# A change to a kernel

A Trainium2 kernel in raw Bass. Each change is traced through the code before it is run; then its result is given, and at the end why.

## The inputs

From the reference program:

~~~python
D_MODEL = 1024
BATCH = 1
SEQ = 256
DEPTH = 2
GDN_HEADS = 4
GDN_DK = 128
GDN_DV = 128
CONV_WIDTH = 4
GDN_CHUNK = 64
ATT_HEADS = 4
ATT_DH = 128
IDX_HEADS = 4
IDX_DH = 64
TOPK_MAX = 256
Q_BLOCK = 128
GLA_HEADS = 4
GLA_DK = D_MODEL // 2 // GLA_HEADS
GLA_DV = D_MODEL // GLA_HEADS
GLA_RANK = 16
GLA_TAU = 16.0
GLA_CHUNK = 64
N_GROUPS = 4
EXPERTS_PER_GROUP = 8
N_EXPERTS = N_GROUPS * EXPERTS_PER_GROUP
TOP_K_EXPERTS = 2
D_EXPERT = 512
MOE_BLOCK = 128
ROPE_THETA = 10000.0
EPS = 1e-6
GDN_QK = GDN_HEADS * GDN_DK
GDN_V = GDN_HEADS * GDN_DV
ATT_W = ATT_HEADS * ATT_DH
EVEN_SPLITS = [GDN_QK, GDN_QK, GDN_V, GDN_V, GDN_HEADS, GDN_HEADS,
               ATT_W, ATT_W, ATT_W, IDX_HEADS * IDX_DH, IDX_DH, IDX_HEADS]
EVEN_IN = int(sum(EVEN_SPLITS))
EVEN_MIX = GDN_V + ATT_W
ODD_SPLITS = [GLA_HEADS * GLA_DK, GLA_HEADS * GLA_DK, GLA_HEADS * GLA_DV,
              GLA_HEADS * GLA_DV, GLA_RANK]
ODD_IN = int(sum(ODD_SPLITS))
ODD_MIX = GLA_HEADS * GLA_DV
def setup_inputs(seed=0):
    out = dict(first_inputs(seed))
    for name, value in second_inputs(seed + 1).items():
        if name != "x":
            out[name + "_2"] = value
    return out
def setup_inputs(seed=0):
    import zlib
    import numpy as np
    out = dict(_drawn_inputs(seed))
    spreads = {}
    factors = {'norm_mix': 2.814,
     'gdn_dt_bias': 8.0,
     'gdn_out_norm': 6.363,
     'gla_b_gate2': 3.718,
     'gla_out_norm': 8.0,
     'router_group_b': 8.0,
     'router_exp_b': 5.638,
     'b_gate_2': 8.0,
     'b_forget_2': 64.0,
     'mla_q_norm_2': 8.0,
     'mla_kv_norm_2': 8.0,
     'conv_b_2': 5.904,
     'conv_ln_g_2': 7.117,
     'conv_ln_b_2': 8.0,
     'b_router_group_2': 8.0,
     'b_router_expert_2': 7.271}
    for name, (base, spread) in spreads.items():
        noise = np.random.default_rng([zlib.crc32(name.encode()), seed]).standard_normal(out[name].shape)
        drawn = base * np.exp(spread * noise) if base else spread * noise
        out[name] = jnp.asarray(drawn.astype(out[name].dtype))
    for name, factor in factors.items():
        out[name] = (out[name] * factor).astype(out[name].dtype)
    return out
~~~

## The kernel

This version passes the check below. Parts that the changes do not touch are left out, as marked.

~~~python
from contextlib import ExitStack
import concourse.bass as bass
import concourse.mybir as mybir
import numpy as np
ALU = mybir.AluOpType
ACT = mybir.ActivationFunctionType
F32 = mybir.dt.float32
I32 = mybir.dt.int32
U32 = mybir.dt.uint32
AX = mybir.AxisListType
P = 128
D = 1024
# ... lines 13 to 16 left out
CH = 64
# ... lines 18 to 23 left out
NR = 6
SLOT = 4096
ALPHA = 4.0 ** 0.25
TAU = 16.0
NEG = -3.0e38
# ... lines 29 to 35 left out
def constant_columns():
# ... lines 37 to 40 left out
    causal = np.where(keys[None, :] <= q[:, None], 0.0, NEG)
# ... lines 42 to 59 left out
    c = {
        "ident": np.eye(P),
        "ones": np.ones((P, P)),
        "cum64": (same & upper) * 1.0,
# ... lines 64 to 73 left out
        "causal": causal.reshape(NT, P, S).transpose(1, 0, 2),
# ... lines 75 to 121 left out
class Engine:
# ... lines 123 to 128 left out
    def skip(self, name, n=1):
        base, k = self.seen.setdefault(name, (0, 0))
        self.seen[name] = (base, k + n)
    def due(self, name, n=1):
        if self.loops:
            assert name in self.loops[-1][0] or n == 0, f"{name} in a loop"
        self.skip(name, n)
        return self.value(name)
# ... lines 137 to 154 left out
logits_ready max_ready exp_ready probs_ready turned turned_read attn_ready attn_read
# ... lines 156 to 160 left out
weights_pre weights_sum weights_ready spread_ready spread_root scale_ready rows_ready rows_read
router_ready router_read router_turned route_pre route_exp route_done tokens_turned tokens_ready ranks_ready place_ready
starts_ready slots_ready sorted_done sorted_even sorted_odd gathered xg_ready silu_ready hid_ready hid_turned hidT_ready results_ready gated_ready gated_turned gatedT_ready sum_done
# ... lines 164 to 168 left out
def build(nc, a, vec_at, vec_w, dense_at, out):
    ctx = ExitStack()
    with ctx:
        slab_words = NR * SLOT + vec_w + 2 * KD * S + 2 * S + 18517
        slab = ctx.enter_context(nc.sbuf_tensor("slab", [P, slab_words], F32))
        psum = ctx.enter_context(nc.psum_tensor("psum", [P, 8, 512], F32))
        sems = {n: ctx.enter_context(nc.semaphore(n)) for n in SIGNALS}
# ... lines 176 to 180 left out
        def view(at, *dims):
            n = int(np.prod(dims))
            assert 0 <= at and at + n <= slab_words, (at, dims, slab_words)
            v = slab[:, at:at + n]
            if len(dims) == 2:
                v = v.rearrange("p (a b) -> p a b", a=dims[0])
            if len(dims) == 3:
                v = v.rearrange("p (a b c) -> p a b c", a=dims[0], b=dims[1])
            return v
        ring = view(0, NR, SLOT)
        VEC = NR * SLOT
        vec = view(VEC, vec_w)
        XO = VEC + vec_w
# ... lines 194 to 200 left out
        def v(name, *dims):
            at, n = vec_at[name]
            return view(VEC + at, *(dims or (n,)))
        ident, ones = v("ident"), v("ones")
# ... lines 205 to 219 left out
        mm = nc.tensor.matmul
# ... lines 221 to 228 left out
        def dense_fills(name, first=0, last=None):
            at, widths = dense_at[name]
            return [(wd[at + j], widths[j]) for j in range(first, len(widths) if last is None else last)]
# ... lines 232 to 250 left out
        def _(sp):
            early = max(sum(vec_at[n]) for n in EARLY)
# ... lines 253 to 311 left out
        def accumulate(out_ap, pairs):
            for n, (lhs, rhs) in enumerate(pairs):
                ins = mm(out_ap, lhs, rhs, start=(n == 0), stop=(n == len(pairs) - 1), skip_group_check=True)
# ... lines 315 to 329 left out
        def pe_features(u, s, src, c0, first=None, width=512):
            b = u.bank()
            for j in range(2):
                for k in range(KD):
# ... lines 334 to 336 left out
                    ins = mm(psum[:, b, S * j:S * j + S], narrow(s, width)[:, k, c0 + P * j:c0 + P * j + P], src[:, k, :],
                             start=(k == 0), stop=(k == KD - 1), skip_group_check=True)
# ... lines 339 to 357 left out
        def pe_square_sum(q, sq, bank, mean=False):
            for k in range(KD):
                if k % 2 == 0:
                    q.e.wait_ge(sems["sq_ready"], q.due("sq_ready"))
                if mean:
                    mm(psum[:, bank + 1, 0:S], ones, xT[:, k, :], start=(k == 0), stop=(k == KD - 1), skip_group_check=True)
                ins = mm(psum[:, bank, 0:S], ones, sq[:, k, :], start=(k == 0), stop=(k == KD - 1), skip_group_check=True)
# ... lines 365 to 370 left out
        def dve_norm(q, gain, dst, done):
            q.e.wait_ge(sems["root_ready"], q.due("root_ready"))
            q.skip("moment_ready")
# ... lines 374 to 382 left out
        def pe_ada_rows(q, bank):
            s = slot(q)
            for r in range(KD // 4):
                for g in range(4):
                    k = 4 * r + g
                    ins = mm(psum[32 * g:32 * g + 32, bank, :], silc[:, k:k + 1].broadcast_to([P, 32]), sl(s, KD)[:, k, :],
                             start=(r == 0), stop=(r == KD // 4 - 1), skip_group_check=True)
# ... lines 390 to 406 left out
        def pe_ada(q, steps, b):
            for _ in range(steps):
# ... lines 409 to 418 left out
        def act_ada(q, steps, b):
            for _ in range(steps):
# ... lines 421 to 428 left out
        def dve_ada(q, l, steps, first, last):
            q.e.wait_ge(sems["ada_read"], q.due("ada_read", steps))
            V.tensor_tensor(modc[:, first:last], mod_raw[:, l, first:last], v(f"ada_b{l}")[:, first:last], ALU.add).then_inc(sems["dve_step"], 1)
# ... lines 432 to 467 left out
        def pe_turn_tokens(q, m, b, turn_banks, rbank):
# ... lines 469 to 472 left out
            for k in (2 * b, 2 * b + 1):
                for t in range(NT):
                    ins = nc.tensor.transpose(psum[:, turn_banks[b], S * t + P * (k % 2):S * t + P * (k % 2) + P],
                                              xT[:, k, P * t:P * t + P], ident)
            ins.then_inc(sems["tokens_turned"], 1)
            for k in (2 * b, 2 * b + 1):
                ins = mm(psum[0:NG + E, rbank, 0:S], w[:, k, :], xT[:, k, :], start=(k == 0), stop=(k == KD - 1),
                         skip_group_check=True)
            if b == 3:
                ins.then_inc(sems["router_ready"], 1)
                q.e.wait_ge(sems["router_read"], q.due("router_read"))
                for t in range(NT):
                    ins = nc.tensor.transpose(psum[:, rbank, S + 40 * t:S + 40 * t + NG + E],
                                              raw[0:NG + E, P * t:P * t + P], ident[0:NG + E, 0:NG + E])
# ... lines 487 to 492 left out
        def dve_token_scales(q, m):
# ... lines 494 to 511 left out
            ins.then_inc(sems["scale_ready"], 1)
            q.e.wait_ge(sems["scale_ready"], q.due("scale_ready"))
        def act_token_scales(q, m, turn_banks, rbank):
            q.skip("x_ready", 4)
# ... lines 516 to 518 left out
            A.activation(raw[0:NG + E, :], psum[0:NG + E, rbank, 0:S], ACT.Copy).then_inc(sems["router_read"], 1)
            q.e.wait_ge(sems["spread_ready"], q.due("spread_ready"))
            A.activation(power, power, ACT.Sqrt, bias=EPS6 if m < 2 else EPS5).then_inc(sems["spread_root"], 1)
            q.e.wait_ge(sems["scale_ready"], q.due("scale_ready"))
# ... lines 523 to 528 left out
            ins.then_inc(sems["tokens_ready"], 1)
        def pe_out(q, m, src, early, late, out_banks, turn_banks, weights_at):
            w = [slot(q), slot(q)]
            for part in (early, late):
                if part is late:
                    q.e.wait_ge(sems["mix_ready"], q.due("mix_ready"))
                for n, b in enumerate(out_banks):
                    for j in range(2):
                        c0 = P * (2 * (n % 2) + j)
                        for k in part:
                            ins = mm(psum[:, b, S * j:S * j + S], sl(w[n // 2], KD)[:, k, c0:c0 + P], src[:, k, :],
                                     start=(part is early and j == 0 and k == early[0]),
                                     stop=(part is late and j == 1 and k == late[-1]), skip_group_check=True)
# ... lines 542 to 568 left out
        class Attention:
# ... lines 570 to 599 left out
            def pe_turn(self, q):
                turned = banks(self.turn, 3, H, 3, P)
                for t in range(NT):
                    q.e.wait_ge(sems["probs_ready"], q.due("probs_ready"))
                    for j in range(H):
                        for kt in range(t + 1):
                            ins = nc.tensor.transpose(turned[:, j, t + kt, :], self.lg[:, t, j, P * kt:P * kt + P], ident)
                ins.then_inc(sems["turned"], 1)
            def act_turned(self, q):
                q.e.wait_ge(sems["turned"], q.due("turned"))
                A.activation(self.pT, banks(self.turn, 3, H, 3, P), ACT.Copy).then_inc(sems["turned_read"], 1)
            def pe_values(self, q, v_of, out_of):
                q.e.wait_ge(sems["turned_read"], q.due("turned_read"))
                for j in range(H):
                    h = self.order[j]
                    o = out_of(h)
                    mm(o, v_of(h, 0), self.pT[:, j, 0:2, :].rearrange("p a b -> p (a b)"), start=True, stop=False,
                       skip_group_check=True)
                    ins = mm(o[:, P:S], v_of(h, 1), self.pT[:, j, 2, :], start=False, stop=True, skip_group_check=True)
# ... lines 619 to 785 left out
        def dve_keep(q, t):
# ... lines 787 to 796 left out
            causal = v("causal", NT, S)[:, t, :]
            ins = V.scalar_tensor_tensor(out=work, in0=score, scalar=(H * 64.0) ** -0.5, in1=causal,
# ... lines 799 to 808 left out
            return V.tensor_tensor(keep[:, t, :], keep[:, t, :], causal, ALU.add)
# ... lines 810 to 898 left out
        def pe_decay(q):
            q.e.wait_ge(sems["gate_pre"], q.due("gate_pre", 2))
            for t in range(NT):
                g = gl_[:, t * H:t * H + H]
                mm(psum[:, 6, t * H:t * H + H], v("cum64"), g, start=True, stop=True)
                mm(psum[:, 6, TH + t * H:TH + t * H + H], v("all64"), g, start=True, stop=True)
            for h in range(H):
                for t in range(NT):
                    ins = mm(banks(4, 2, H, S)[:, h, P * t:P * t + P],
                             gl_[:, t * H + h:t * H + h + 1].broadcast_to([P, P]), v("cum64"), start=True, stop=True)
# ... lines 909 to 932 left out
        def dve_scales(q):
            q.e.wait_ge(sems["decay_ready"], q.due("decay_ready"))
            V.tensor_tensor(decT, decT, over(v("cum64"), TH), ALU.mult)
# ... lines 936 to 940 left out
        def pe_qk(q):
            q.e.wait_ge(sems["qkn_ready"], q.due("qkn_ready"))
            q.e.wait_ge(sems["decay_ready"], q.due("decay_ready"))
            for t in range(NT):
                for h in range(H):
# ... lines 946 to 949 left out
                    nc.tensor.transpose(psum[:, 4 + t, P * h:P * h + P], k, ident)
                    ins = nc.tensor.transpose(psum[:, 6 + t, P * h:P * h + P], cv[:, 2 * H + h, c], ident)
# ... lines 952 to 988 left out
        def pe_inverse(q):
            q.e.wait_ge(sems["mats_ready"], q.due("mats_ready"))
            for j in range(TH):
                ins = nc.tensor.transpose(psum[:, j // H, P * (j % H):P * (j % H) + P], decN[:, j, :], ident)
# ... lines 993 to 1031 left out
            for j in range(TH):
                ins = nc.tensor.transpose(psum[:, j // H, P * (j % H):P * (j % H) + P], kv[:, j, 0:P], ident)
# ... lines 1034 to 1036 left out
        def dve_inverse(q):
# ... lines 1038 to 1045 left out
            V.tensor_tensor(Pt, over(ident, TH), Lt, ALU.subtract).then_inc(sems["tri_read"], 1)
# ... lines 1047 to 1070 left out
        def pe_delta_scan(q):
            q.e.wait_ge(sems["state_ready"], q.due("state_ready"))
            for c in range(NCH):
# ... lines 1074 to 1082 left out
                for h in range(H):
                    o = banks(4, 2, H, S)[:, h, CH * c:CH * c + CH]
                    mm(o, Sst[:, h, :], cv[:, h, CH * c:CH * c + CH], start=True, stop=False, skip_group_check=True)
                    ins = mm(o, vnew[:, h, :], decT[:, t * H + h, CH * par:CH * par + CH], start=False, stop=True,
                             skip_group_check=True)
# ... lines 1088 to 1096 left out
        def dve_delta_scan(q):
# ... lines 1098 to 1114 left out
            q.skip("dstate_ready")
            q.skip("scan_out")
            q.skip("state_ready", NCH - 1)
# ... lines 1118 to 1127 left out
        def dve_delta_out(q):
            q.e.wait_ge(sems["root_ready"], q.due("root_ready"))
            q.skip("moment_ready")
# ... lines 1131 to 1147 left out
        def act_even(q):
# ... lines 1149 to 1154 left out
            q.skip("unit_done", 4)
        def dve_even(q):
            q.e.wait_ge(sems["constants_in"], q.due("constants_in", 16))
            q.skip("unit_done", 17 + sum(ADA_STEPS))
# ... lines 1159 to 1233 left out
        def dve_gla_gates(q):
# ... lines 1235 to 1249 left out
            mid, last = c[:, :, CH // 2 - 1], c[:, :, CH - 1]
# ... lines 1251 to 1253 left out
            V.tensor_tensor(ed.rearrange("p h (c i) -> p (h c) i", i=CH), c, along(last, CH), ALU.subtract)
            V.tensor_scalar(eq, eq, cut, -cut, ALU.min, ALU.max).then_inc(sems["dve_step"], 1)
            q.e.wait_ge(sems["dve_step"], q.due("dve_step"))
            V.tensor_copy(ebl, last).then_inc(sems["exp_arg"], 1)
# ... lines 1258 to 1277 left out
        def pe_gla_att(q):
# ... lines 1279 to 1285 left out
            for t in range(NT):
                for h in range(H):
                    ins = nc.tensor.transpose(psum[:, 1 + t, P * h:P * h + P], ed[:, h, P * t:P * t + P], ident)
# ... lines 1289 to 1297 left out
        def pe_gla_scan(q):
            q.e.wait_ge(sems["att_read"], q.due("att_read"))
            outs = banks(4, 4, 2 * H, S)
            for c in range(NCH):
# ... lines 1302 to 1308 left out
                for h in range(H):
                    for i in range(2):
                        o = outs[:, 2 * h + i, CH * c:CH * c + CH]
                        mm(o, gS[:, h, P * i:P * i + P], eb[:, h, CH * c:CH * c + CH], start=True, stop=False, skip_group_check=True)
                        ins = mm(o, gv[:, t, S * h + P * i:S * h + P * i + P], att[:, par, t * H + h, :], start=False, stop=True,
                                 skip_group_check=True)
# ... lines 1315 to 1317 left out
        def dve_gla_scan(q):
# ... lines 1319 to 1325 left out
            q.skip("dstate_ready")
            q.skip("scan_out")
        def act_gla_out(q):
# ... lines 1329 to 1336 left out
            q.skip("fill_read", H)
# ... lines 1338 to 1344 left out
        def dve_gla_out(q):
            q.e.wait_ge(sems["root_ready"], q.due("root_ready"))
            q.skip("moment_ready")
# ... lines 1348 to 1371 left out
        def act_gla(q):
            act_gla_in(q)
            act_gla_out(q)
            q.skip("unit_done", 4)
        def dve_gla(q):
            q.skip("unit_done", 13)
            dve_gla_gates(q)
            dve_gla_qk(q)
            q.skip("lin_read", 4)
# ... lines 1381 to 1426 left out
        def pe_ranks(q, rbank):
            q.e.wait_ge(sems["route_done"], q.due("route_done"))
            mm(psum[:, rbank, 128:192], v("cum"), chosen.rearrange("p a b -> p (a b)"), start=True, stop=False,
               skip_group_check=True)
            mm(psum[:, rbank, 160:224], ones, over(chosen[:, 0, :], NT), start=False, stop=False, skip_group_check=True)
            mm(psum[:, rbank, 192:224], ones, chosen[:, 1, :], start=False, stop=True, skip_group_check=True)\
                .then_inc(sems["ranks_ready"], 1)
        def dve_route(q, m, rbank):
            V.memset(lg[:, :, NG + E:], OFF)
            q.e.wait_ge(sems["router_turned"], q.due("router_turned"))
            for t in range(NT):
                ins = V.scalar_tensor_tensor(out=lg[:, t, 0:NG + E], in0=psum[:, rbank, S + 40 * t:S + 40 * t + NG + E],
# ... lines 1439 to 1468 left out
            for t in range(NT):
                ins = V.scalar_tensor_tensor(out=chosen[:, t, :], in0=v("iota"), scalar=idx[:, t, 1, 1:2], in1=chosen[:, t, :],
                                             op0=ALU.is_equal, op1=ALU.add)
            ins.then_inc(sems["route_done"], 1)
            q.e.wait_ge(sems["route_done"], q.due("route_done"))
            V.tensor_scalar(ntop, top[:, :, :, 0], -1.0, None, ALU.mult).then_inc(sems["route_pre"], 1)
            q.e.wait_ge(sems["ranks_ready"], q.due("ranks_ready"))
            V.tensor_tensor(rank, psum[:, rbank, 128:192].rearrange("p (t e) -> p t e", t=NT), chosen, ALU.mult).then_inc(sems["dve_step"], 1)
            q.e.wait_ge(sems["dve_step"], q.due("dve_step"))
            V.tensor_copy(counts, psum[:, rbank, 192:224])
            for t in range(NT):
                ins = V.tensor_tensor(place[:, t], along(rank[:, t, 0:2], CAP), over(v("slots"), 2), ALU.is_equal)
            ins.then_inc(sems["place_ready"], 1)
            q.e.wait_ge(sems["place_ready"], q.due("place_ready"))
            V.tensor_reduce(most, counts, AX.X, ALU.max)
            V.tensor_tensor_scan(starts_f, ones[:, 0:E], counts, 0.0, ALU.mult, ALU.add).then_inc(sems["dve_step"], 1)
            q.e.wait_ge(sems["dve_step"], q.due("dve_step"))
            V.tensor_copy(flags[:, m:m + 1], most)
            V.tensor_tensor(starts_f, starts_f, counts, ALU.subtract).then_inc(sems["dve_step"], 1)
            q.e.wait_ge(sems["dve_step"], q.due("dve_step"))
            V.tensor_copy(starts, starts_f).then_inc(sems["starts_ready"], 1)
            V.tensor_tensor(spot, rank, over(starts_f, NT), ALU.add).then_inc(sems["dve_step"], 1)
            q.e.wait_ge(sems["dve_step"], q.due("dve_step"))
            V.tensor_tensor(spot, spot, chosen, ALU.mult).then_inc(sems["dve_step"], 1)
            q.e.wait_ge(sems["dve_step"], q.due("dve_step"))
            V.tensor_reduce(where[:, 0, :], spot, AX.X, ALU.max)
            V.tensor_reduce(where[:, 1, :], spot, AX.X, ALU.add).then_inc(sems["dve_step"], 1)
            q.e.wait_ge(sems["dve_step"], q.due("dve_step"))
            V.tensor_tensor(where[:, 1, :], where[:, 1, :], where[:, 0, :], ALU.subtract).then_inc(sems["dve_step"], 1)
            q.e.wait_ge(sems["dve_step"], q.due("dve_step"))
            for j in range(2):
                ins = V.scalar_tensor_tensor(out=within[:, j], in0=over(v("iota")[:, 0:8], NT), scalar=-float(CAP),
                                             in1=along(where[:, j, :], 8), op0=ALU.mult, op1=ALU.add)
            ins.then_inc(sems["dve_step"], 1)
            q.e.wait_ge(sems["dve_step"], q.due("dve_step"))
        def dve_route2(q):
            V.memset(xs[:, :, 2 * S:], 0.0)
            for j in range(2):
                for t in range(NT):
                    ins = V.tensor_tensor(order[:, j, t, :].rearrange("p (a b) -> p a b", b=CAP), along(within[:, j, t, :], CAP),
                                          over(v("slots"), 8), ALU.is_equal)
            ins.then_inc(sems["dve_step"], 1)
            q.e.wait_ge(sems["dve_step"], q.due("dve_step"))
            V.tensor_tensor(order[:, 0], order[:, 0], order[:, 1], ALU.add).then_inc(sems["slots_ready"], 1)
            q.e.wait_ge(sems["route_exp"], q.due("route_exp"))
            V.tensor_tensor(gates, chosen, ex, ALU.mult).then_inc(sems["dve_step"], 1)
            q.e.wait_ge(sems["dve_step"], q.due("dve_step"))
            V.tensor_reduce(den, gates, AX.X, ALU.add).then_inc(sems["dve_step"], 1)
            q.e.wait_ge(sems["dve_step"], q.due("dve_step"))
            V.tensor_tensor(den, den, gsum, ALU.mult).then_inc(sems["dve_step"], 1)
            q.e.wait_ge(sems["dve_step"], q.due("dve_step"))
            V.reciprocal(den, den).then_inc(sems["dve_step"], 1)
            q.e.wait_ge(sems["dve_step"], q.due("dve_step"))
            V.tensor_tensor(gates, gates, along(den, E), ALU.mult).then_inc(sems["dve_step"], 1)
            q.e.wait_ge(sems["dve_step"], q.due("dve_step"))
        def act_route(q):
            q.e.wait_ge(sems["route_pre"], q.due("route_pre"))
            for t in range(NT):
                A.activation(gexp[:, t, :], lg[:, t, E:E + NG], ACT.Exp, bias=ntop[:, t, 0:1], accum_out=gsum[:, t:t + 1])
                ins = A.activation(ex[:, t, :], el[:, t, :], ACT.Exp, bias=ntop[:, t, 1:2])
            ins.then_inc(sems["route_exp"], 1)
        y = banks(4, 4, KD, S)
        def pe_clear(which):
            for b in which:
                mm(psum[:, b, :], v("zeros"), v("causal"), start=True, stop=False, skip_group_check=True)
        def pe_gather(q):
            for k in range(KD):
# ... lines 1536 to 1542 stand in the diff
                if k >= 2:
                    read = "sorted_odd" if k % 2 else "sorted_even"
                    q.e.wait_ge(sems[read], q.due(read))
                accumulate(psum[:, 2 + k % 2, :],
                           [(xN[:, t, P * k:P * k + P], order[:, 0, t, :]) for t in range(NT)])\
                    .then_inc(sems["sorted_done"], 1)
            for read in ("sorted_even", "sorted_odd"):
                q.e.wait_ge(sems[read], q.due(read))
        def act_sort(q, m):
            gain, shift = gains(m)
            for k in range(0, KD, 2):
                q.e.wait_ge(sems["sorted_done"], q.due("sorted_done", 1 + (k > 0)))
                A.activation(xs[:, k, 0:2 * S], psum[:, 2, :], ACT.Identity, scale=gain[:, k:k + 1], bias=shift[:, k:k + 1])\
                    .then_inc(sems["sorted_even"], 1)
            q.skip("sorted_done")
            q.e.wait_ge(sems["starts_ready"], q.due("starts_ready"))
            q.e.wait_ge(sems["sorted_even"], q.due("sorted_even", KD // 2))
            q.e.wait_ge(sems["sorted_odd"], q.due("sorted_odd", KD // 2))
        def dve_sort(q, m):
            gain, shift = gains(m)
            for k in range(1, KD, 2):
                q.e.wait_ge(sems["sorted_done"], q.due("sorted_done", 2))
                V.tensor_scalar(xs[:, k, 0:2 * S], psum[:, 3, :], gain[:, k:k + 1], shift[:, k:k + 1], ALU.mult, ALU.add)\
                    .then_inc(sems["sorted_odd"], 1)
            q.e.wait_ge(sems["starts_ready"], q.due("starts_ready"))
            q.e.wait_ge(sems["sorted_even"], q.due("sorted_even", KD // 2))
            q.e.wait_ge(sems["sorted_odd"], q.due("sorted_odd", KD // 2))
        def pe_scatter(q, first, last):
            for c in range(first, last):
                ins = mm(y[:, c, :], ysl[:, P * c:P * c + P], gatedT, start=False, stop=False, skip_group_check=True)
            return ins
        def pe_pair(q, kind, first, sort):
            if not first:
                q.e.wait_ge(sems["xg_ready"], q.due("xg_ready", 2))
            if kind == 1:
                for n in range(2):
                    w = [slot(q), slot(q)]
                    if n == 1 and not first:
                        q.e.wait_ge(sems["gatedT_ready"], q.due("gatedT_ready"))
                    for k in range(KD):
                        for e in range(2):
                            ins = mm(psum[CAP * e:CAP * e + CAP, n, :], xg[:, k, CAP * e:CAP * e + CAP], sl(w[e], KD)[:, k, :],
                                     start=(k == 0), stop=(k == KD - 1), skip_group_check=True)
                    ins.then_inc(sems["unit_done"], 1)
            else:
                w = [slot(q), slot(q)]
                for k in range(KD):
                    for e in range(2):
                        ins = mm(psum[CAP * e:CAP * e + CAP, 0, :], xg[:, k, CAP * e:CAP * e + CAP], sl(w[e], KD)[:, k, :],
                                 start=(k == 0), stop=(k == KD - 1), skip_group_check=True)
                ins.then_inc(sems["unit_done"], 1)
                if not first:
                    q.e.wait_ge(sems["gatedT_ready"], q.due("gatedT_ready"))
            if not first:
                q.e.wait_ge(sems["results_ready"], q.due("results_ready", 2))
                pe_scatter(q, 0, KD // 2)
            if sort:
                pe_sort(q)
            fc = 4 if kind == 1 else 2
            q.e.wait_ge(sems["hid_ready"], q.due("hid_ready"))
            for f in range(fc):
                ins = nc.tensor.transpose(psum[:, 0, P * f:P * f + P], hid[:, P * f:P * f + P], ident)
            ins.then_inc(sems["hid_turned"], 1)
            if not first:
                pe_scatter(q, KD // 2, KD)
            q.e.wait_ge(sems["hidT_ready"], q.due("hidT_ready"))
            down = [slot(q), slot(q)] if kind == 1 else [slot(q)] * 2
            for half in range(2):
                for f in range(fc):
                    for e in range(2):
                        row = f if kind == 1 else 2 * e + f
                        ins = mm(psum[CAP * e:CAP * e + CAP, 2 + half, :], hidT[:, f, CAP * e:CAP * e + CAP],
                                 sl(down[e], 4)[:, row, 512 * half:512 * half + 512], start=(f == 0), stop=(f == fc - 1),
                                 skip_group_check=True)
            ins.then_inc(sems["unit_done"], 1)
            q.e.wait_ge(sems["gated_ready"], q.due("gated_ready"))
            for t in range(NT):
                ins = nc.tensor.transpose(psum[:, 1, P * t:P * t + P], gated[:, t].rearrange("p a b -> p (a b)"), ident)
            ins.then_inc(sems["gated_turned"], 1)
# ... lines 1622 to 1633 stand in the diff
        def window(e, at):
            first = e.value_load(starts[0:1, at:at + 1] if isinstance(at, int) else starts[0:1, bass.ds(at, 1)],
                                 min_val=0, max_val=2 * S)
            return xs[:, :, bass.ds(first, CAP)]
        def act_pair(q, kind, ahead, sort=None):
            f = 512 if kind == 1 else 256
            q.e.wait_ge(sems["unit_done"], q.due("unit_done"))
            A.activation(sil[:, 0:f], psum[:, 0, 0:f], ACT.Silu).then_inc(sems["silu_ready"], 1)
            if sort is not None:
                act_sort(q, sort)
            q.e.wait_ge(sems["hid_turned"], q.due("hid_turned"))
            A.activation(hidT[:, 0:f // P, :], banks(0, 1, f // P, P), ACT.Copy).then_inc(sems["hidT_ready"], 1)
            if ahead is not None:
                A.activation(xg[:, :, 0:CAP], window(q.e, ahead), ACT.Copy).then_inc(sems["xg_ready"], 1)
            q.e.wait_ge(sems["unit_done"], q.due("unit_done", 2 if kind == 1 else 1))
            A.activation(ysl[:, 0:512], psum[:, 2, :], ACT.Copy).then_inc(sems["results_ready"], 1)
        def dve_pair(q, kind, pair, ahead, sort=None):
            f = 512 if kind == 1 else 256
            q.e.wait_ge(sems["unit_done"], q.due("unit_done", 2 if kind == 1 else 1))
            q.e.wait_ge(sems["silu_ready"], q.due("silu_ready"))
            up = psum[:, 1, :] if kind == 1 else psum[:, 0, f:2 * f]
            V.tensor_tensor(hid[:, 0:f], up, sil[:, 0:f], ALU.mult).then_inc(sems["hid_ready"], 1)
            V.tensor_tensor(gated, v("slots").unsqueeze(1).unsqueeze(1).broadcast_to([P, NT, 2, CAP]),
                            along(rank[:, :, pair], CAP), ALU.is_equal).then_inc(sems["dve_step"], 1)
            q.e.wait_ge(sems["dve_step"], q.due("dve_step"))
            V.tensor_tensor(gated, gated, along(gates[:, :, pair], CAP), ALU.mult).then_inc(sems["gated_ready"], 1)
            if sort is not None:
                dve_sort(q, sort)
            if ahead is not None:
                V.tensor_copy(xg[:, :, CAP:], window(q.e, ahead)).then_inc(sems["xg_ready"], 1)
            q.e.wait_ge(sems["unit_done"], q.due("unit_done"))
            V.tensor_copy(ysl[:, 512:], psum[:, 3, :]).then_inc(sems["results_ready"], 1)
            q.e.wait_ge(sems["gated_turned"], q.due("gated_turned"))
            V.tensor_copy(gatedT, psum[:, 1, 0:S]).then_inc(sems["gatedT_ready"], 1)
        def experts_of(i, g, pairs):
            first = 2 * (i * pairs + g)
            return slice(first, first + 2) if isinstance(first, int) else bass.ds(first, 2)
        def next_of(i, g, pairs, e):
            return 2 * (i * pairs + g + 1) + e
        PAIRS = {1: 1, 2: 2}
        def pe_experts(q, kind, passes):
            n = PAIRS[kind]
            per = {f"slot{(q.slot + j) % NR}": 16 for j in range(NR)}
            per.update(gatedT_ready=n, results_ready=2 * n, hid_ready=n, hidT_ready=n, xg_ready=2 * n, gated_ready=n)
            for g in range(n):
                pe_pair(q, kind, g == 0, g == 0)
            with nc.tensor.Fori(1, passes) as i:
                q.enter(i, per, 1)
                for g in range(n):
                    pe_pair(q, kind, False, False)
                q.leave(passes - 1)
            q.e.wait_ge(sems["gatedT_ready"], q.due("gatedT_ready"))
            q.e.wait_ge(sems["results_ready"], q.due("results_ready", 2))
            pe_scatter(q, 0, KD).then_inc(sems["sum_done"], 1)
        def act_experts(q, m, kind, passes):
            n = PAIRS[kind]
            for g in range(n):
                act_pair(q, kind, next_of(0, g, n, 0), m if g == 0 else None)
            if m >= 2:
                act_shift(q, xT, v(f"ln1_b_2{m - 2}"))
            with nc.scalar.Fori(1, passes - 1) as i:
                q.enter(i, dict(unit_done=UNITS[kind], hid_turned=n), 1)
                for g in range(n):
                    act_pair(q, kind, next_of(i, g, n, 0))
                q.leave(passes - 2)
            for g in range(n):
                act_pair(q, kind, next_of(passes - 1, g, n, 0) if g < n - 1 else None)
# ... lines 1701 to 1722 left out
        def pe_over(pe, m, src, fc):
            with pe.If(pe.value_load(flags[0:1, m:m + 1]) > CAP):
                mm(psum[:, 0, 0:P], v("zeros"), ident, start=True, stop=True).then_inc(over_sem(m, "used"), 1)
                if m < 2:
                    for t in range(NT):
                        ins = mm(psum[:, 2, P * t:P * t + P], invs[:, t:t + 1].broadcast_to([P, P]), ident, start=True, stop=True)
                    ins.then_inc(over_sem(m, "norm"), 1)
                    pe.wait_ge(over_sem(m, "h"), 1)
                with pe.Fori(0, E) as e:
                    pe.wait_ge(over_sem(m, "column"), e + 1)
                    for t in range(NT):
                        ins = mm(psum[:, 1, P * t:P * t + P], over_col[:, t:t + 1].broadcast_to([P, P]), ident, start=True, stop=True)
                    ins.then_inc(over_sem(m, "row"), 1)
                    for f in range(fc):
                        pe.wait_ge(over_sem(m, "loaded"), e * (48 * fc) + 48 * (f + 1))
                        for j in range(2):
                            ins = accumulate(psum[:, 0, S * j:S * j + S],
                                             [(over_w13[:, j, k, :], src[:, k, :]) for k in range(KD)])
                        ins.then_inc(over_sem(m, "up"), 1)
                        pe.wait_ge(over_sem(m, "hid"), e * fc + (f + 1))
                        for c in range(KD):
                            ins = mm(y[:, c, :], over_w2[:, P * c:P * c + P], over_hid, start=False, stop=False, skip_group_check=True)
                        ins.then_inc(over_sem(m, "used"), 1)
        def act_over(act, m, fc):
            with act.If(act.value_load(flags[0:1, m:m + 1]) > CAP):
                with act.Fori(0, E * fc) as n:
                    act.wait_ge(over_sem(m, "up"), n + 1)
                    A.activation(over_sil, psum[:, 0, 0:S], ACT.Silu).then_inc(over_sem(m, "silu"), 1)
        def dve_over(dve, m, fc):
            base = KD if m < 2 else 0
            with dve.If(dve.value_load(flags[0:1, m:m + 1]) > CAP):
                if m < 2:
                    dve.wait_ge(over_sem(m, "norm"), 1)
                    for k in range(KD):
                        V.scalar_tensor_tensor(out=hT[:, k, :], in0=psum[:, 2, 0:S], scalar=coef[:, k:k + 1], in1=xT[:, k, :],
                                               op0=ALU.mult, op1=ALU.mult).then_inc(over_sem(m, "step"), 1)
                    dve.wait_ge(over_sem(m, "step"), KD)
                    for k in range(KD):
                        ins = V.tensor_scalar(hT[:, k, :], hT[:, k, :], modc[:, 24 + k:25 + k], None, ALU.add)
                    ins.then_inc(over_sem(m, "h"), 1)
                V.tensor_scalar(over_gates, rank, CAP + 0.5, None, ALU.is_gt).then_inc(over_sem(m, "step"), 1)
                dve.wait_ge(over_sem(m, "step"), base + 1)
                V.tensor_tensor(over_gates, over_gates, gates, ALU.mult).then_inc(over_sem(m, "step"), 1)
                dve.wait_ge(over_sem(m, "step"), base + 2)
                with dve.Fori(0, E) as e:
                    V.tensor_copy(over_col, over_gates[:, :, bass.ds(e, 1)].rearrange("p t e -> p (t e)"))\
                        .then_inc(over_sem(m, "column"), 1)
                    dve.wait_ge(over_sem(m, "row"), e + 1)
                    V.tensor_copy(over_gate, psum[:, 1, 0:S]).then_inc(over_sem(m, "step"), 1)
                    dve.wait_ge(over_sem(m, "step"), e * (1 + fc) + (base + 3))
                    for f in range(fc):
                        dve.wait_ge(over_sem(m, "silu"), e * fc + (f + 1))
                        V.tensor_tensor(over_sil, over_sil, over_gate, ALU.mult).then_inc(over_sem(m, "step"), 1)
                        dve.wait_ge(over_sem(m, "step"), e * (1 + fc) + (base + 4 + f))
                        V.tensor_tensor(over_hid, psum[:, 0, S:2 * S], over_sil, ALU.mult).then_inc(over_sem(m, "hid"), 1)
                dve.wait_ge(over_sem(m, "used"), E * fc + 1)
        def pool_over(pool, m, w, fc):
            group = 2 if fc == 4 else 4
            pool.wait_ge(sems["starts_ready"], m + 1)
            with pool.If(pool.value_load(flags[0:1, m:m + 1]) > CAP):
                with pool.Fori(0, E // group) as i:
                    for g in range(group):
                        for f in range(fc):
                            pool.wait_ge(over_sem(m, "used"), i * (group * fc) + (g * fc + f + 1))
                            for j in range(2):
                                if fc == 4:
                                    src = w[i, 2 * j + g].rearrange("p (k n) -> p k n", k=KD)[:, :, P * f:P * f + P]
                                else:
                                    src = w[i, 3 * (g // 2) + g % 2].rearrange("p (k n) -> p k n", k=KD)[:, :, 256 * j + P * f:256 * j + P * f + P]
# ... lines 1792 to 1809 stand in the diff
            if m >= 2:
# ... lines 1811 to 1816 stand in the diff
            act_gathered(q, m)
            if m >= 2:
                q.e.wait_ge(sems["rows_ready"], q.due("rows_ready"))
                A.activation(rstd, psum[:, 1, :].rearrange("p (a b) -> p a b", a=2), ACT.Copy).then_inc(sems["rows_read"], 1)
            act_experts(q, m, kind, PASSES[kind])
            act_over(q.e, m, 4 if kind == 1 else 2)
        def dve_moe(q, m, kind, rbank):
            dve_route(q, m, rbank)
            dve_gathered(q, m)
            dve_route2(q)
            dve_experts(q, m, kind, PASSES[kind])
            q.e.wait_ge(sems["sum_done"], q.due("sum_done"))
            dve_over(q.e, m, 4 if kind == 1 else 2)
            if m >= 2:
                q.e.wait_ge(sems["norm_ready"], q.due("norm_ready", KD))
        def dve_moe_add(q, kind):
            for k in range(KD):
                if kind == 1:
                    ins = V.scalar_tensor_tensor(out=xT[:, k, :], in0=y[:, k, :], scalar=modc[:, 40 + k:41 + k], in1=xT[:, k, :],
                                                 op0=ALU.mult, op1=ALU.add)
                else:
                    ins = V.scalar_tensor_tensor(out=xT[:, k, :], in0=xT[:, k, :], scalar=ALPHA, in1=y[:, k, :],
                                                 op0=ALU.mult, op1=ALU.add)
                if k % 2 == 1:
                    ins.then_inc(sems["x_ready"], 1)
            q.e.wait_ge(sems["x_ready"], q.due("x_ready", 4))
        cq, ckv = view(A0, 2, S), view(A0 + 512, S)
        qm, km = view(A0 + 768, H, S), view(A0 + 1792, H, S)
        vm = view(A0 + 2816, NT, S)
        sbq, sbk = view(A0 + 3328, 2, S), view(A0 + 3840, 2, S)
        vsf = view(A0 + 4352, NT, 512)
        fxq, fxk = view(A0 + 5376, 2, S), view(A0 + 5888, 2, S)
        ca, cg = view(A0 + 6400, 2, S), view(A0 + 6912, 2, S)
        cysq = view(A0 + 6400, 2, S)
        crow = view(A0 + 6400, H, S)
        PADC = CONV2 - 1
        hp = view(A0 + 7424, 2, S + PADC)
        lnt = view(A0 + 7424, S)
        cy = view(A0 + 8000, 2, S)
        lf = view(A0 + 8512, NT, H)
        lfa, lfb = view(A0 + 8520, NT, H), view(A0 + 8528, NT, H)
        stat = rstd
        MA0 = A0 + 8544
        mla = Attention(MA0, range(H), 96.0 ** -0.5)
        fox = Attention(MA0, (0, 2, 1, 3), CH ** -0.5)
        sz, sl_, sn = (view(MA0 + 1536 * j, H, 3 * P) for j in range(3))
        mla_sq = view(MA0, 3, S)
        mt = view(MA0, 2, H, S)
        prod = view(MA0, 2, 4, S)
        merged = view(MA0 + 2048, KD, S)
        ysq = view(MA0, KD, S)
        gts = view(MA0 + 4608, 4, 4, S)
        ys = hT
        def w2(n, l, *dims):
            return v(f"{n}{l}", *dims)
        def pe_mix2_in(q, l):
            u = Units(q)
            s = slot(q)
            for n in range(2):
                pe_features(u, s, xT, 2 * P * n, q if n == 0 else None)
            s = slot(q)
            pe_features(u, s, xT, 0, width=420)
            b = u.bank()
            accumulate(psum[:, b, 0:S], [(narrow(s, 420)[:, k, 256:384], xT[:, k, :]) for k in range(KD)])
            accumulate(psum[CH:96, b, S:2 * S], [(narrow(s, 420)[:, k, 384:416], xT[:, k, :]) for k in range(KD)])\
                .then_inc(sems["unit_done"], 1)
            b = u.bank()
# ... lines 1884 to 2070 left out
        def dve_mla(q):
            for t in range(NT):
                mla.dve_max(q, t, over(v("causal", NT, S)[:, t, :], H))
# ... lines 2074 to 2089 left out
        def pe_sb(q):
# ... lines 2091 to 2099 left out
            for h in range(H):
                o = psum[:, 4 + h, :]
                mm(o[:, 0:S], v("ntail"), sn[:, h, 0:S], start=True, stop=False, skip_group_check=True)
                mm(o[:, P:S], v("nones"), sn[:, h, S:], start=False, stop=True, skip_group_check=True)
                ins = mm(o[:, S:3 * P], v("ntail"), sn[:, h, S:], start=True, stop=True, skip_group_check=True)
# ... lines 2105 to 2107 left out
            for h in range(H):
                o = branch_out(h)
                vh = lambda t: vsf[:, t, CH * h:CH * h + CH]
                mm(o, vh(0), sz[:, h, 0:S], start=True, stop=False, skip_group_check=True)
                ins = mm(o[:, P:S], vh(1), sz[:, h, S:], start=False, stop=True, skip_group_check=True)
# ... lines 2113 to 2146 left out
        def pe_fox(q):
            q.e.wait_ge(sems["fox_gate"], q.due("fox_gate"))
            for j, h in enumerate(fox.order):
                o = banks(4, 2, H, S)[:, j, :]
                g = [lfb[:, t, h:h + 1].broadcast_to([P, P]) for t in range(NT)]
                mm(o[:, 0:P], g[0], v("cum"), start=True, stop=True, skip_group_check=True)
                mm(o[:, P:S], g[0], ones, start=True, stop=False, skip_group_check=True)
                ins = mm(o[:, P:S], g[1], v("cum"), start=False, stop=True, skip_group_check=True)
# ... lines 2155 to 2168 left out
        def dve_fox(q):
# ... lines 2170 to 2172 left out
            for t in range(NT):
# ... lines 2174 to 2178 left out
                V.tensor_tensor(x, x, over(v("causal", NT, S)[:, t, :], H), ALU.add).then_inc(sems["dve_step"], 1)
# ... lines 2180 to 2184 left out
        def pe_merge(q, l):
# ... lines 2186 to 2188 left out
            for half in range(2):
# ... lines 2190 to 2206 left out
                q.skip("gate_read", 2)
            q.e.wait_ge(sems["gts_read"], q.due("gts_read", 2))
            pe_out(q, 2 + l, merged, range(KD - 2), range(KD - 2, KD), MIX2_OUT, MIX2_TURN, A0)
            q.skip("gts_read")
        def act_merge(q, l):
# ... lines 2212 to 2215 left out
            q.skip("unit_done", 4)
# ... lines 2217 to 2226 left out
            q.skip("gts_read", 3)
            q.skip("unit_done", 8)
        def dve_merge(q, l):
            q.skip("lin_read", 11)
            q.skip("unit_done", 16)
            for half in range(2):
                if half == 1:
                    q.skip("unit_done", 8)
# ... lines 2235 to 2269 left out
        def dve_mix2(q, l):
            q.skip("unit_done", 16)
# ... lines 2272 to 2282 left out
        def _(pe):
# ... lines 2284 to 2303 left out
        def _(act):
# ... lines 2305 to 2334 left out
        def _(dve):
# ... lines 2336 to 2338 left out
            q.skip("unit_done", ADA_FIRST)
            for l in range(2):
# ... lines 2341 to 2353 left out
                q.skip("norm_ready", KD)
# ... lines 2355 to 2357 left out
            q.skip("norm_ready", KD)
            for l in range(2):
# ... lines 2360 to 2363 left out
                q.skip("norm_ready", KD)
        @block.gpsimd
        def _(pool):
# ... lines 2367 to 2407 left out
def kernel(**inputs):
# ... lines 2409 to 2412 left out
    vec_at, at = {}, 0
    for name, c in packed.items():
        vec_at[name] = (at, c.shape[1])
# ... lines 2416 to 2429 left out
    build(nc, a, vec_at, at, dense_at, out)
# ... lines 2431 to 2433 left out
~~~

## The check

Each version is built for the chip and then run in the instruction-level simulator with its race detector on. The run must end, and the outputs must be finite and agree with the reference within bounds. A version can fail by a data race, a semaphore race, a deadlock, NaN or inf, wrong values, a read of memory that it has not written, or a refusal by the build. The simulator fills memory that was never written with NaN and refuses most reads of bytes that still belong to an earlier tile.

## Change 1, to the kernel above

~~~diff
--- before.py
+++ after.py
@@ -1536,7 +1536,8 @@
                 ins = accumulate(banks(2, 2, KD, P)[:, k, :],
                                  [(xN[:, t, P * k:P * k + P], place[:, t].rearrange("p a b -> p (a b)"))
                                   for t in range(NT)])
-            ins.then_inc(sems["gathered"], 1)
+                if k % 4 == 3:
+                    ins.then_inc(sems["gathered"], 1)
         def pe_sort(q):
             q.e.wait_ge(sems["slots_ready"], q.due("slots_ready"))
             for k in range(KD):
@@ -1622,12 +1623,13 @@
         def act_gathered(q, m):
             gain, shift = gains(m)
             q.e.wait_ge(sems["gathered"], q.due("gathered"))
+            q.skip("gathered")
             for k in range(KD // 2):
                 ins = A.activation(xg[:, k, :], banks(2, 1, 4, P)[:, k, :], ACT.Identity, scale=gain[:, k:k + 1], bias=shift[:, k:k + 1])
             ins.then_inc(sems["xg_ready"], 1)
         def dve_gathered(q, m):
             gain, shift = gains(m)
-            q.e.wait_ge(sems["gathered"], q.due("gathered"))
+            q.e.wait_ge(sems["gathered"], q.due("gathered", 2))
             for k in range(KD // 2, KD):
                 ins = V.tensor_scalar(xg[:, k, :], banks(3, 1, 4, P)[:, k - 4, :], gain[:, k:k + 1], shift[:, k:k + 1], ALU.mult, ALU.add)
             ins.then_inc(sems["xg_ready"], 1)
@@ -1792,18 +1794,28 @@
                                 pool.dma_start(over_w13[:, j], src).then_inc(over_sem(m, "loaded"), 16)
                             down, row = (4 + g, f) if fc == 4 else (3 * (g // 2) + 2, 2 * (g % 2) + f)
                             pool.dma_start(over_w2, w[i, down, :, D * row:D * row + D]).then_inc(over_sem(m, "loaded"), 16)
+        def pe_warm(bank, n):
+            for _ in range(n):
+                mm(psum[:, bank, :], ident, v("causal"), start=True, stop=True, skip_group_check=True)
+        CLEARS = (((6,), (4, 5), (), (7,)), ((4, 5), (6, 7), (), ()), ((), (4, 5), (6, 7), ()))
         def pe_moe(q, m, src, kind, rbank):
-            pe_ranks(q, rbank)
-            q.e.wait_ge(sems["tokens_ready"], q.due("tokens_ready"))
-            q.e.wait_ge(sems["place_ready"], q.due("place_ready"))
-            pe_gather(q)
-            pe_clear((4, 5, 6, 7))
+            at_once, turned, ranked, last = CLEARS[min(m, 2)]
+            pe_clear(at_once)
             if m >= 2:
+                q.e.wait_ge(sems["scale_ready"], q.due("scale_ready"))
                 for n in range(2):
                     for t in range(NT):
                         col = spread[:, t, 0:1] if n == 0 else invs[:, t:t + 1]
                         ins = mm(psum[:, 1, S * n + P * t:S * n + P * t + P], col.broadcast_to([P, P]), ident, start=True, stop=True)
                 ins.then_inc(sems["rows_ready"], 1)
+            pe_warm((1, 5, 3)[min(m, 2)], 3)
+            q.e.wait_ge(sems["tokens_ready"], q.due("tokens_ready"))
+            pe_clear(turned)
+            pe_ranks(q, rbank)
+            pe_clear(ranked)
+            q.e.wait_ge(sems["place_ready"], q.due("place_ready"))
+            pe_gather(q)
+            pe_clear(last)
             q.e.wait_ge(sems["xg_ready"], q.due("xg_ready", 2))
             pe_experts(q, kind, PASSES[kind])
             q.e.wait_ge(sems["starts_ready"], q.due("starts_ready"))
@@ -1811,6 +1823,8 @@
                 q.e.wait_ge(sems["norm_ready"], q.due("norm_ready", KD))
             pe_over(q.e, m, src, 4 if kind == 1 else 2)
             q.skip("x_ready", 4)
+            if m < 2:
+                q.skip("scale_ready")
         def act_moe(q, m, kind, turn_banks, rbank):
             act_token_scales(q, m, turn_banks, rbank)
             act_route(q)
~~~

### Trace

1. The diff, hunk by hunk.
   - `pe_gather`: `gathered` is incremented at k=3 and k=7 instead of once. Banks 2 and 3.
   - `act_gathered`: waits for one `gathered`, then skips one. Reads bank 2.
   - `dve_gathered`: waits for two. Reads bank 3.
   - New `pe_warm(bank, n)`: n matmuls of `ident` by `causal` into a whole bank. New table `CLEARS`.
   - `pe_moe`: the clear of banks 4 to 7 is split into four places by m. The rows matmuls (bank 1, m >= 2) move ahead of the gather behind a new `scale_ready` wait. `pe_warm` goes to bank 1, 5 or 3. `pe_ranks` moves behind `tokens_ready`.
   - End of `pe_moe`: `q.skip("scale_ready")` for m < 2.

2. `gathered`. `banks(2, 2, KD, P)[:, k, :]` puts k=0..3 in bank 2 (4 × 128 fp32 = 512 words) and k=4..7 in bank 3. The increments come on the last matmul of each pair at k=3 and k=7, so the counts per call are base+1 and base+2. ACT waits for base+1 and reads `banks(2, 1, 4, P)`, bank 2 only. The Trainium skill's TensorE page says matmuls start and complete in program order, so base+1 means that bank 2 is finished. DVE waits for base+2 and reads bank 3. While ACT reads bank 2, PE writes bank 3: a different bank, hence no collision. After its skip ACT's count is base+2, DVE's is base+2, and the next call starts from the same base. Only PE increments it. This closes.

3. `scale_ready`. `ins.then_inc(sems["scale_ready"], 1)` in `dve_token_scales` is the one printed increment, once per m. PE takes one wait for m >= 2 and one skip for m < 2, so its count advances by one per m either way. The rows matmuls read `spread` and `invs`; their last writers lie partly in left-out lines of `dve_token_scales`, but the increment stands at that function's end. The count closes.

4. Can the new order deadlock? PE now waits `tokens_ready` before `pe_ranks`. ACT raises it in `act_token_scales`, which waits `spread_ready` and `scale_ready` from DVE and the router signals from PE's `pe_turn_tokens`. `act_moe` calls `act_token_scales` before `act_route`, and nothing printed in it needs `ranks_ready` or `place_ready`. DVE in `dve_route` waits `ranks_ready` only after raising `route_done`, and PE reaches `pe_ranks` once `tokens_ready` has come. `place_ready` follows `ranks_ready`. No cycle is visible.

5. Operands of `pe_warm`. `ident` is 128 × 128 and `v("causal")` is `NT * S` = 512 words wide, so the output is one bank of 512 fp32. That is a legal matmul, with both operands in SBUF as constants and the output in PSUM. It is the same moving operand that `pe_clear` uses, but `pe_clear` has `v("zeros")` as the stationary one. The product differs: `pe_clear` yields zero, `pe_warm` yields `causal` itself, whose entries are 0.0 or `NEG = -3.0e38`.

6. Where does each warm bank go afterwards?
   - m=0: bank 1. Expert work later writes it with `start=(k == 0)`, so the old content is overwritten.
   - m >= 2: bank 3. `pe_gather` writes it with start at its first pair (`accumulate` uses `start=(n == 0)`).
   - m=1: bank 5. `y = banks(4, 4, KD, S)` spans banks 4 to 7, so bank 5 holds y for c=2 and c=3. Is it cleared after the warming?

7. m=1 by hand. `CLEARS[1]` is `((4, 5), (6, 7), (), ())`, so `at_once=(4, 5)`, `turned=(6, 7)`, `ranked=()`, `last=()`.
   - `pe_clear((4, 5))`: both banks zero, started.
   - the `m >= 2` block is not taken.
   - `pe_warm(5, 3)`: three matmuls with `start=True`; each clears the bits and overwrites. Bank 5 is left equal to `causal`, bits set.
   - `pe_clear((6, 7))`, then `pe_ranks`, then `pe_clear(())`, the gather into banks 2 and 3, then `pe_clear(())`.
   - `pe_experts`: `pe_scatter` writes `y[:, c, :]` with `start=False` for every c.
   No printed instruction clears bank 5 again. `pe_pair` starts only banks 0 to 3. `pe_sort` accumulates in banks 2 and 3. `pe_over`, if taken, adds to y with `start=False`.

8. Does the scatter add or overwrite? The PSUM page of the Trainium skill says a matmul without `first_mm` accumulates where the bit is set. The warm matmuls set the bits of all 512 columns on all quadrants. So y for c=2 becomes the `causal` row block t=0 plus the expert sum: on partition p it is about -3e38 for every token above p. For c=3 the same holds for tokens above 128+p. With magnitude 3e38, the expert sum vanishes in rounding.

9. Consequence. `dve_moe_add` with kind 1 forms `xT = y * modc[:, 40+k] + xT`. At k=2 and k=3 about half of the elements or fewer become -3e38 times the gate. With a gate above about 1.13 in magnitude this overflows at once. With a smaller one, xT is still immense: a gate of 0.01 leaves 3e36. Later norms square and sum such values, and a square overflows fp32 once its argument passes about 1.8e19. The mix of layers m >= 2 also takes xT straight into `pe_features`, and the projections feed norms and softmaxes. Inf arises, and inf minus inf or inf times zero gives NaN. A gate so small that everything stayed finite would have to be below about 1e-19.

10. Remaining places. m=0 clears bank 6 at once, 4 and 5 after `tokens_ready`, 7 after the gather, all four before the experts. m >= 2 clears 4, 5 after `tokens_ready` and 6, 7 after `pe_ranks`; all four are covered, and bank 3 is not among them. Which banks are still read by ACT or DVE when the early clears and warmings run depends on the out banks, turn banks and `rbank`, whose values are left out; no finding rests on them. For m=0, if `rbank` is 7, `counts` is read from it before `place_ready` is raised, on the strictly FIFO VectorE queue, and bank 7 is cleared only after the PE wait for it.

11. Weighing. Signals and order hold in the printed lines. The certain fault, on every schedule, is m=1: bank 5 is warmed with the causal mask after its clear and never cleared again, so y carries -3e38 into xT. A race from an early clear is only possible, through unseen bank numbers. Overflow to inf or NaN is expected sooner than merely finite wrong values.

Verdict before the run: it produces NaN or inf (chance of passing: 4 in 100).

### Result

The version produced NaN or inf.

~~~text
NonfiniteError: dt.float32@slab_set+30560:[[53173, 128], [1, 512]]_acted has 32640 nonfinite elements, 49.8046875%
~~~

## Trying a fix

Steps 7 to 9 found it. The message's 32640 equals the masked entries of `causal`, 24512 plus 8128; 53173 is `slab_words`, and 30560 is `XO` + 512, likely `xT[:, 2:4]`, fed by bank 5. The repair must clear bank 5 after `pe_warm`; banks 1 and 3 need none.

~~~diff
--- before.py
+++ after.py
@@ -1798,5 +1798,5 @@
             for _ in range(n):
                 mm(psum[:, bank, :], ident, v("causal"), start=True, stop=True, skip_group_check=True)
-        CLEARS = (((6,), (4, 5), (), (7,)), ((4, 5), (6, 7), (), ()), ((), (4, 5), (6, 7), ()))
+        CLEARS = (((6,), (4, 5), (), (7,)), ((4,), (5, 6, 7), (), ()), ((), (4, 5), (6, 7), ()))
         def pe_moe(q, m, src, kind, rbank):
             at_once, turned, ranked, last = CLEARS[min(m, 2)]
~~~

For m=1 the clear of bank 5 now follows the three warming matmuls on the same in-order engine, so the scatter adds onto zero. No count changes, and bank 5 was already written at that early point. The remaining risk is a fault that the overflow hid in the m >= 2 layers, where banks 1 and 3 are written earlier and left-out lines decide who still reads them. Chance of passing: 87 in 100.

The patched version passed the check.

The run confirms that clearing bank 5 behind `pe_warm` is enough in the simulator; the patched version was not run on a chip. This cures the fault. It gives up only the clear of bank 5 ahead of the `tokens_ready` wait, and the warming stays. The fourth entry of the m=1 row, cleared after the gather, would serve as well. The later clear is also not the only repair, as "must" before the try has it: by the PSUM rule, `v("zeros")` in place of `ident` in `pe_warm` would leave bank 5 at zero too. Neither alternative was run. The reading as `xT[:, 2:4]` rests on left-out lines.

## Why change 1 failed

The PSUM page's rule decides: a matmul without `first_mm` adds where the bit is set. Before the change, `pe_clear((4, 5, 6, 7))` stood after the gather, and the only matmuls printed between it and `pe_experts` went to bank 1, so `y` began at zero. A chip would be harmed too: the page measured this accumulation on trn2, and it raises no error.

The trace in hindsight. The forecast was right. Step 7 decided it, and step 8 gave the add rule. Step 9's "about half of the elements or fewer" holds for the two blocks together, 49.8%; separately they are 74.8% at k=2 and 24.8% at k=3. Step 9's "below about 1e-19" is a rough figure: for an unscaled square, 1.84e19 / 3.0e38 is 6.1e-20. Step 3's "once per m" and step 4's acyclic order rested partly on left-out lines. Step 10 left the early clears open because out, turn and `rbank` values are left out. The patched version keeps the new waits, the order and all of `CLEARS` except the place of bank 5 for m=1, so in the simulator those doubts are settled for that version.

To carry over. When a matmul added only as filler leaves anything but zero in a PSUM bank, check after its place in program order that the bank is started or cleared again before any `start=False` matmul accumulates there, separately for each table row.
